# A change to a kernel

A Trainium2 kernel in Tile for eight cores. Each change is traced through the code before it is run; then its result is given, and at the end why.

## The inputs

From the reference program:

~~~python
D_MODEL = 1024
BATCH = 1
SEQ = 512
DEPTH = 2
GRID_W = 64
CTX_LEN = 256
HG_WIDTH = D_MODEL // 2
HG_HEADS = HG_WIDTH // 128
HG_DK = HG_WIDTH // HG_HEADS
HG_DV = HG_DK
ML_WIDTH = D_MODEL - HG_WIDTH
ML_HEADS = 4
ML_DK = ML_WIDTH // ML_HEADS // 2
ML_DV = ML_WIDTH // ML_HEADS
ML_CONV = 3
MIX_WIDTH = HG_WIDTH + ML_WIDTH
PROJ_DIM = 5 * HG_WIDTH + 2 * ML_HEADS * ML_DK + 2 * ML_WIDTH + 4 * ML_HEADS
CHUNK = 64
D_FF = 2816
N_EXPERTS = 8
TOP_K = 2
D_EXPERT = D_FF // TOP_K
DEEPNORM_ALPHA = (2 * DEPTH) ** 0.25
DEEPNORM_BETA = (8 * DEPTH) ** -0.25
LN_EPS = 1e-5
RMS_EPS = 1e-6
kernel_name = "hgrn2_mlstm_hybrid_dit_moe"
_drawn_inputs = setup_float32
def setup_float32(seed: int = 0) -> dict:
    key = jax.random.key(0)
    ks = jax.random.split(key, 24)
    nrm = jax.random.normal
    f32 = jnp.float32
    n_dense = (DEPTH + 1) // 2
    n_moe = DEPTH // 2
    d_in = D_MODEL ** -0.5
    ig_b = 0.1 * nrm(ks[10], (DEPTH, 2, 1, ML_HEADS), f32)
    fg_b = jnp.linspace(3.0, 6.0, ML_HEADS, dtype=f32) + 0.1 * nrm(ks[11], (DEPTH, 2, 1, ML_HEADS), f32)
    return {
        "x": nrm(ks[0], (BATCH, SEQ, D_MODEL), f32),
        "c": nrm(ks[1], (BATCH, D_MODEL), f32),
        "ctx": nrm(ks[2], (BATCH, CTX_LEN, D_MODEL), f32),
        "c_ctx": nrm(ks[3], (D_MODEL,), f32),
        "w_ada": 0.5 * d_in * nrm(ks[4], (DEPTH, D_MODEL, 6 * D_MODEL), f32),
        "b_ada": 0.02 * nrm(ks[5], (DEPTH, 6 * D_MODEL), f32),
        "w_in": d_in * nrm(ks[6], (DEPTH, D_MODEL, PROJ_DIM), f32),
        "ml_conv_w": (ML_CONV ** -0.5) * nrm(ks[7], (DEPTH, ML_CONV, 2 * ML_HEADS * ML_DK), f32),
        "ml_conv_b": 0.02 * nrm(ks[8], (DEPTH, 2 * ML_HEADS * ML_DK), f32),
        "hg_lower_bound": 0.1 * nrm(ks[9], (DEPTH, 2, HG_WIDTH), f32),
        "ml_gate_bias": jnp.concatenate([ig_b, fg_b], axis=2),
        "hg_norm": 1.0 + 0.05 * nrm(ks[12], (DEPTH, HG_HEADS, HG_DV), f32),
        "ml_norm": 1.0 + 0.05 * nrm(ks[13], (DEPTH, ML_HEADS, ML_DV), f32),
        "w_out": DEEPNORM_BETA * (MIX_WIDTH ** -0.5) * nrm(ks[14], (DEPTH, MIX_WIDTH, D_MODEL), f32),
        "ln_g": 1.0 + 0.05 * nrm(ks[15], (DEPTH, 2, D_MODEL), f32),
        "ln_b": 0.02 * nrm(ks[16], (DEPTH, 2, D_MODEL), f32),
        "ffn_w_gate_up": d_in * nrm(ks[17], (n_dense, D_MODEL, 2 * D_FF), f32),
        "ffn_w_down": DEEPNORM_BETA * (D_FF ** -0.5) * nrm(ks[18], (n_dense, D_FF, D_MODEL), f32),
        "router_w": d_in * nrm(ks[19], (n_moe, D_MODEL, N_EXPERTS), f32),
        "router_b": 0.01 * nrm(ks[20], (n_moe, N_EXPERTS), f32),
        "moe_w_gate_up": d_in * nrm(ks[21], (n_moe, N_EXPERTS, D_MODEL, 2 * D_EXPERT), f32),
        "moe_w_down": DEEPNORM_BETA * (D_EXPERT ** -0.5) * nrm(ks[22], (n_moe, N_EXPERTS, D_EXPERT, D_MODEL), f32),
    }
def setup_float32(seed=0):
    import zlib
    import numpy as np
    out = dict(_drawn_inputs(seed))
    spreads = {}
    factors = {'ctx': 6.237,
     'c_ctx': 4.363,
     'b_ada': 4.366,
     'ml_conv_b': 8.0,
     'hg_lower_bound': 23.779,
     'hg_norm': 8.0,
     'ml_norm': 8.0,
     'router_b': 47.431}
    for name, (base, spread) in spreads.items():
        noise = np.random.default_rng([zlib.crc32(name.encode()), seed]).standard_normal(out[name].shape)
        drawn = base * np.exp(spread * noise) if base else spread * noise
        out[name] = __import__('jax').numpy.asarray(drawn.astype(out[name].dtype))
    for name, factor in factors.items():
        out[name] = (out[name] * factor).astype(out[name].dtype)
    return out
def setup_inputs():
    return {k: jnp.asarray(v).astype(jnp.bfloat16) for k, v in setup_float32(0).items()}
~~~

## The kernel

This version passes the check below. Parts that the changes do not touch are left out, as marked.

~~~python
import contextlib
import ml_dtypes
import numpy as np
import concourse.bass as bass
import concourse.tile as tile
from concourse import mybir
F32 = mybir.dt.float32
BF = mybir.dt.bfloat16
U8 = mybir.dt.uint8
ALU = mybir.AluOpType
AF = mybir.ActivationFunctionType
RG = [list(range(8))]
# ... lines 13 to 15 left out
T = 768
LN32 = float(np.log(32.0))
MASKED = (1, 2, 4, 8)
SCAN = (
    """
ms K K2 f:0 f:1 F pp:1 O z c:0 q:0 w:0 q:1 w:1 proj:2:0 l0:0 proj:2:1 l0:1 L0 w:2 O2:1 O2:0 v:0
L:1 p:0 v:1 cv:0 vc:0 c:1
# ... lines 23 to 32 stand in the diff
L:1 p:0 v:1 cv:0 vc:0 c:1
L:2 p:1 v:2 vc:1 cv:1 c:2
# ... lines 35 to 43 stand in the diff
    mybir.EngineType.PE,
    mybir.EngineType.Activation,
    mybir.EngineType.DVE,
    mybir.EngineType.Pool,
    mybir.EngineType.SP,
# ... lines 49 to 59 left out
def _consts(nc):
# ... lines 61 to 63 left out
    for nts in ((0, 1), (2, 3, 4, 5)):
        for ab in range(2):
            for nt in nts:
                for q in range(8):
                    own[part, 16 * nt + 8 * ab + (7 - q if ab else q)] = 1.0
# ... lines 69 to 80 left out
    for h in MASKED + DIRECT:
        same = (i[:, None] // (2 * h)) == (i[None, :] // (2 * h))
        jf = (i[:, None] % (2 * h)) < h
        isec = (i[None, :] % (2 * h)) >= h
        masks.append((same & jf & isec).astype(np.uint8))
# ... lines 86 to 106 left out
def kernel(tc, ins, outs):
# ... lines 108 to 117 left out
    with es:
        P1 = es.enter_context(tc.tile_pool(name="consts", bufs=1))
        W = es.enter_context(tc.tile_pool(name="weights", bufs=1))
        FW = es.enter_context(tc.tile_pool(name="ffnw", bufs=7))
        A = es.enter_context(tc.tile_pool(name="acts", bufs=1))
        PS = es.enter_context(tc.tile_pool(name="psum", bufs=1, space=bass.MemoryType.PSUM))
        def ps(name):
            return PS.tile([128, 512], F32, name=name, tag="ps", bufs=5)
        def lv(name):
            return PS.tile([128, 512], F32, name=name, tag="lv", bufs=3)
        V, S, G, TE, SP = nc.vector, nc.scalar, nc.gpsimd, nc.tensor, nc.sync
        def mm(out, lhsT, rhs, start, stop, **kw):
            TE.matmul(out=out, lhsT=lhsT, rhs=rhs, start=start, stop=stop, **kw)
        def gate(dst, src):
            G.tensor_copy(dst, src)
# ... lines 133 to 135 left out
        def busy(n, w, p=None):
            p = lv("busy") if p is None else p
            for _ in range(n):
                mm(p[:, 0:w], onesb[:], onesb[:, 0:1].to_broadcast([128, w]), True, True)
        def vcopy(o, i):
            V.tensor_copy(o, i)
        def scopy(o, i):
            S.activation(o, i, AF.Copy)
        def chunk(name):
            return FW.tile([128, 6144], BF, name=name, tag="ch")
        vrA = P1.tile([28, 128], BF, name="vrA")
        SP.dma_start(out=vrA[8:16, :], in_=ins["c_ctx"][:].rearrange("(k p) -> k p", p=128))
        S.dma_start(out=vrA[0:8, :], in_=ins["c"][0].rearrange("(k p) -> k p", p=128))
        fx = P1.tile([128, 2, 128], BF, name="fx")
        SP.dma_start(out=fx[:], in_=c_fixed[:, :, :])
        S.dma_start(out=vrA[16:28, :], in_=ins["b_ada"][:, :].rearrange("l (k p) -> (l k) p", p=128))
# ... lines 152 to 159 left out
        S.dma_start(out=pm4[:], in_=c_perm[bass.ds(d, 1), :, :, :].rearrange("o p x f -> (o p) x f"))
        perms, idb, ownp = (pm4[:, 0, :], pm4[:, 1, :]), fx[:, 0, :], fx[:, 1, :]
        vrB = P1.tile([90, 128], BF, name="vrB")
        G.dma_start(out=vrB[0:32, :], in_=ins["ln_g"][:, :, :].rearrange("l i (k p) -> (l i k) p", p=128))
        G.dma_start(out=vrB[32:64, :], in_=ins["ln_b"][:, :, :].rearrange("l i (k p) -> (l i k) p", p=128))
        G.dma_start(out=vrB[64:72, :], in_=ins["hg_norm"][:, :, :].rearrange("l h p -> (l h) p"))
        G.dma_start(out=vrB[72:80, :], in_=ins["ml_norm"][:, :, :].rearrange("l h p -> (l h) p"))
        G.dma_start(out=vrB[80:82, :], in_=ins["hg_lower_bound"][:, 0, :])
        cw = ins["ml_conv_w"][:, :, :].rearrange("l t (s c) -> (l t) s c", s=2)
        cb = ins["ml_conv_b"][:, :].rearrange("l (s c) -> l s c", s=2)
        G.dma_start(out=vrB[82:88, :].rearrange("r (s c) -> r s c", s=2), in_=cw[:, :, bass.ds(64 * h, 64)])
        G.dma_start(out=vrB[88:90, :].rearrange("r (s c) -> r s c", s=2), in_=cb[:, :, bass.ds(64 * h, 64)])
        ds2 = P1.tile([128, 2], F32, name="ds2")
        G.dma_start(out=ds2[:], in_=c_dsel[bass.ds(d, 1), :, :].rearrange("o p f -> (o p) f"))
# ... lines 174 to 177 left out
        def load_a(l, after=None):
# ... lines 179 to 184 left out
        def load_b(l, wA, wV, after=None):
# ... lines 186 to 199 left out
        def load_g(l, after=None):
            w = ins["w_in"][l].rearrange("(k p) n -> p k n", p=128)
            wG = W.tile([128, 8, 2, 512], BF, name=f"wG{l}", tag="wG")
            if after is not None:
                gate(wG[0:1, 0, 0, 0:1], after)
            SP.dma_start(out=wG[:, :, 0, :], in_=w[:, :, 2048:2560])
            SP.dma_start(out=wG[:, :, 1, :], in_=w[:, :, 3600:4112])
            return wG
        def load_o(l):
            wO = W.tile([128, 8, 1024], BF, name=f"wO{l}", tag="wG")
# ... lines 210 to 215 left out
        def load_ffn(c, after=None):
            ch = chunk("ffc")
# ... lines 218 to 230 left out
        def warm(func, src):
            dm = A.tile([1, 1], F32, name="dm", tag="dm", bufs=4)
            S.activation(dm[:], src, func, bias=epsc[0:1, 0:1], scale=0.0)
# ... lines 234 to 272 left out
        with tc.collective(replica_groups=RG, shared_outs=[malls[0][:]], sems=1) as cc:
            (recv,) = cc.sems
            inc = cc.remote_dma_broadcast_einops(malls[0][:], mrow0[:], remote_sem=recv, repeat="R p f -> S p R f")
            lwa = load_a(0, mrow0[0:1, 0:1])
            cc.wait_inc(recv, inc, acquire=[malls[0][:]])
        cf = P1.tile([128, 385], F32, name="cf")
        G.dma_start(out=cf[:], in_=c_f32[:, :])
        idf, upper, negm = cf[:, 0:128], cf[:, 128:256], cf[:, 256:384]
        mk = P1.tile([128, 6, 128], U8, name="mk")
        G.dma_start(out=mk[:], in_=c_mask[:, :, :])
# ... lines 283 to 285 left out
        for name, nt in (("ctx", 2), ("x", 4)):
# ... lines 287 to 292 left out
        wG = load_g(0)
# ... lines 294 to 311 left out
        vc = P1.tile([128, 90], F32, name="vc")
        rwf = P1.tile([128, 8, 8], F32, name="rwf")
# ... lines 314 to 327 left out
        def tap_consts():
            for l in range(2):
                c0, c2 = vc[:, 82 + 3 * l : 83 + 3 * l], vc[:, 84 + 3 * l : 85 + 3 * l]
# ... lines 331 to 345 left out
        def own_tokens():
            for half in range(2):
                pxo = ps("pxo")
                for k in range(4):
                    mm(pxo[:, 96 * k : 96 * k + 96], xo[:, 512 * half + 128 * k : 512 * half + 128 * k + 128], ownp[0:96, 0:96], True, True)
                V.tensor_copy(xrt[:, 4 * half : 4 * half + 4, :], pxo[:, 0:384].rearrange("p (k t) -> p k t", k=4))
# ... lines 352 to 357 left out
        def lncol(l, i):
            o = (l * 2 + i) * 8
            return vc[:, o : o + 8], vc[:, 32 + o : 40 + o]
        gpr = {}
        def fold(l, i, l2, m_shift, m_scale):
            g, b = lncol(l, i)
            t = P1.tile([128, 2, 2, 8], F32, name=f"gpr{l}{i}")
            G.tensor_tensor(
                t[:, :, 0, :], modc[l2][:, :, 8 * m_scale : 8 * m_scale + 8], g.unsqueeze(1).to_broadcast([128, 2, 8]), ALU.mult
            )
            G.tensor_tensor(
                t[:, :, 1, :], modc[l2][:, :, 8 * m_scale : 8 * m_scale + 8], b.unsqueeze(1).to_broadcast([128, 2, 8]), ALU.mult
# ... lines 370 to 372 left out
        def layer_norm(xr, pv, l, m, i, nctx, ntok):
# ... lines 374 to 376 left out
            pst = ps("pst")
            for half in range(2):
                k0, k1 = 4 * half, 4 * half + 4
                if nctx:
                    V.tensor_tensor(u[:, k0:k1, 0:nctx], pv[half][:, :, 0:nctx], mbc(l, 1, m, k0, k1, nctx), ALU.mult)
                V.tensor_tensor(
                    u[:, k0:k1, nctx:ntok], pv[half][:, :, nctx:ntok], mbc(l, 0, m, k0, k1, ntok - nctx), ALU.mult
                )
                uv = u[:, k0:k1, 0:ntok]
                V.scalar_tensor_tensor(uv, xr[:, k0:k1, 0:ntok], ALPHA, uv, ALU.mult, ALU.add)
                G.tensor_copy(ub[:, k0:k1, 0:ntok], uv)
                S.activation(us[:, k0:k1, 0:ntok], uv, AF.Square)
            for half in range(2):
                for c, src in ((0, ub), (1, us)):
                    for k in range(4 * half, 4 * half + 4):
# ... lines 392 to 399 left out
            if i == 0:
                busy(8, 512)
            st3 = A.tile([128, 3, 96], F32, name="st3", tag="st3")
            mu, rs, t0 = (st3[:, x, 0:ntok] for x in range(3))
            V.tensor_scalar_mul(mu, pst[:, 0:ntok], 1.0 / 1024)
# ... lines 405 to 417 stand in the diff
            return nt
        def modulated(nt, l, i, nctx, ntok, dt, tag):
            hm = A.tile([128, 8, 96], dt, name="hm", tag=tag)
            t = gpr[l, i]
            def cols(c, x, k0, k1, n):
                return t[:, c, x, k0:k1].unsqueeze(2).to_broadcast([128, k1 - k0, n])
            if nctx:
                tmc = A.tile([128, 8, 32], F32, name="tmc", tag="ktok")
                G.tensor_tensor(tmc[:], nt[:, :, 0:nctx], cols(1, 0, 0, 8, nctx), ALU.mult)
                G.tensor_tensor(hm[:, :, 0:nctx], tmc[:], cols(1, 1, 0, 8, nctx), ALU.add)
            nx = ntok - nctx
            tmp = A.tile([128, 5, 64], F32, name="hmt", tag="sq", bufs=2)
            V.tensor_tensor(tmp[:], nt[:, 0:5, nctx:ntok], cols(0, 0, 0, 5, nx), ALU.mult)
            V.tensor_tensor(hm[:, 0:5, nctx:ntok], tmp[:], cols(0, 1, 0, 5, nx), ALU.add)
            for k in range(5, 8):
                S.activation(
                    hm[:, k, nctx:ntok],
                    nt[:, k, nctx:ntok],
# ... lines 436 to 440 left out
        def affine(nt, l, i, ntok):
            x2 = A.tile([128, 8, 96], F32, name="x2", tag="xres", bufs=2)
            g, b = lncol(l, i)
            xv = x2[:, :, 0:ntok]
            G.tensor_tensor(xv, nt[:, :, 0:ntok], g.unsqueeze(2).to_broadcast([128, 8, ntok]), ALU.mult)
            G.tensor_tensor(xv, xv, b.unsqueeze(2).to_broadcast([128, 8, ntok]), ALU.add)
            return x2
        xg = None
        for l in range(2):
# ... lines 450 to 457 left out
            if l == 1:
                hT = A.tile([128, 8, T], BF, name="hT", tag="hT")
            sh = {}
            src = xg if l else xt
            for i in range(2):
                sh["p", 0, i] = ps("pj")
            ph = {}
            def turn(k, part):
                a, b = ((0, 2), (2, 6))[part]
                p = ph[k, part] = (ps if part else lv)("ph")
# ... lines 468 to 504 left out
            Qf, Kf, f1, sgq = (scr[:, 768 * x : 768 * x + 768] for x in range(4))
            QB = [A.tile([128, T], BF, name=f"QB{x}", tag=f"QB{x}") for x in range(2)]
            KB = [A.tile([128, T], BF, name=f"KB{x}", tag=f"KB{x}") for x in range(2)]
            at = A.tile([128, 6, 128], BF, name="at", tag="at")
# ... lines 509 to 513 left out
            ab, lf, cs, Bc, ac, nac, fl = (g6[:, x, :] for x in range(7))
# ... lines 515 to 526 left out
            c0 = 128 * lt0
            def clear():
# ... lines 529 to 536 left out
            def proj(j, i, part=None):
# ... lines 538 to 543 left out
            def proj_both(j):
                for i in range(2):
                    sh["p", j, i] = ps("pj")
# ... lines 547 to 552 left out
            def feat_f(i):
                a, b = seg(i)
                S.activation(sgq[:, a:b], sh["p", 0, i][:, 0 : b - a], AF.Tanh, scale=0.5)
                V.tensor_scalar(Kf[:, a:b], sgq[:, a:b], kfc[:, l, 0:1], kfc[:, l, 1:2], ALU.mult, ALU.add)
                V.tensor_scalar(f1[:, a:b], sgq[:, a:b], kfc[:, l, 2:3], kfc[:, l, 3:4], ALU.mult, ALU.add)
                S.activation(KB[0][:, a:b], Kf[:, a:b], AF.Copy)
            def feat_q(i):
                a, b = seg(i)
                p = sh["p", 1, i]
                sq = A.tile([128, 384], F32, name="sq", tag="sq", bufs=2)
                S.activation(sq[:], p[:, 0 : b - a], AF.Tanh, scale=0.5)
                V.scalar_tensor_tensor(Qf[:, a:b], sq[:], 1.0, p[:, 0 : b - a], ALU.add, ALU.mult)
                S.activation(QB[0][:, a:b], Qf[:, a:b], AF.Copy)
            def fprod():
                fts = [f1]
                for x in range(7):
                    nb = T >> (x + 1)
# ... lines 570 to 572 left out
                    fts.append(fn)
                sh["ft"] = fts
            def halves(t, hh, half, start):
                return t[:, start:T].rearrange("p (b two e) -> p b two e", two=2, e=hh)[:, :, half, :]
            def update(x):
                if x == 1:
                    V.tensor_tensor(Qf[:, c0:T], Qf[:, c0:T], f1[:, c0:T], ALU.mult)
                    return
                hh = 1 << (x - 2)
                nb = T // (2 * hh)
                fv = sh["ft"][x - 2][:, 0 : 2 * nb].rearrange("p (b two) -> p b two", two=2)
                s0 = c0 // (2 * hh)
                qv = halves(Qf, hh, 1, c0)
                V.tensor_tensor(qv, qv, fv[:, s0:, 0].unsqueeze(2).to_broadcast([128, nb - s0, hh]), ALU.mult)
                kv = halves(Kf, hh, 0, 0)
                G.tensor_tensor(kv, kv, fv[:, :, 1].unsqueeze(2).to_broadcast([128, nb, hh]), ALU.mult)
            def casts(x):
                if x == 0:
                    return
                qb, kb = QB[x % 2], KB[x % 2]
                if x == 1:
                    S.activation(qb[:, c0:T], Qf[:, c0:T], AF.Copy)
                elif x == 8:
                    S.activation(kb[:, 0:640], Kf[:, 0:640], AF.Copy)
# ... lines 597 to 605 stand in the diff
                if g < 2 - len(GO):
                    return
                n = g - (2 - len(GO))
                (ga, gb_), pl = GO[n], sh["pl", 0][n]
                for lt in range(ga, gb_):
                    o, t0 = 128 * (lt - ga), 128 * lt
                    mm(pl[:, o : o + 128], KB[0][:, t0 : t0 + 128], QB[0][:, t0 : t0 + 128], True, True)
            def first_rest():
                update(1)
                merge(0)
            def levelmm(x):
                hh = 1 << max(x - 1, 0)
                qb, kb = QB[x % 2], KB[0 if x == 1 else x % 2]
                direct = hh in DIRECT
                if not direct or hh == DIRECT[0]:
                    sh["pl", x] = [lv("pl") for _ in GO]
                tiles = sh["pl", 5 if direct else x]
                for (ga, gb_), pl in zip(GO, tiles):
                    for lt in range(ga, gb_):
                        o, t0 = 128 * (lt - ga), 128 * lt
                        if hh in DIRECT[1:]:
                            for b in range(0, 128, 2 * hh):
                                mm(
                                    pl[b : b + hh, o + b + hh : o + b + 2 * hh],
                                    kb[:, t0 + b : t0 + b + hh],
                                    qb[:, t0 + b + hh : t0 + b + 2 * hh],
# ... lines 632 to 634 left out
                        else:
                            mm(pl[:, o : o + 128], kb[:, t0 : t0 + 128], qb[:, t0 : t0 + 128], True, True)
            def merge(x):
                for (ga, gb_), pl in zip(GO, sh["pl", x]):
                    n = gb_ - ga
                    V.copy_predicated(
                        at[:, ga:gb_, :],
                        mk[:, x, :].unsqueeze(1).to_broadcast([128, n, 128]),
                        pl[:, 0 : 128 * n].rearrange("p (n w) -> p n w", n=n),
                    )
            def level(x):
# ... lines 646 to 651 left out
            def gates_mm():
                pgz = ps("pgz")
# ... lines 654 to 657 left out
            def chain(x):
# ... lines 659 to 696 left out
            def logsig(x):
# ... lines 698 to 711 left out
            def chain_mm(x):
# ... lines 713 to 742 left out
            def maskrow(x):
# ... lines 744 to 751 left out
            def conv(i):
# ... lines 753 to 764 left out
            def conv_silu(i):
# ... lines 766 to 782 left out
            def kt(x):
# ... lines 784 to 788 left out
            def kv(x):
# ... lines 790 to 795 left out
            def stt(lt):
                st = sts[lt % 2]
# ... lines 798 to 819 left out
            def att_e(j):
                i0 = max(j, lt0) * 128
                wdt = T - i0
                if j < 2:
                    et = sh["et", j] = A.tile([128, T], F32, name="et", tag="et", bufs=2)
                else:
                    et = sh["et", j] = (sgq, zc[:, 0:512], zs[:, 0:384], zs[:, 384:768])[j - 2]
# ... lines 827 to 842 left out
                    V.tensor_tensor(mt[:, a:b], psj[:, 0 : b - a], sh["et", j][:, a:b], ALU.mult)
# ... lines 844 to 854 left out
            def att_n(x):
# ... lines 856 to 858 left out
                dn = A.tile([128, 2, 3], F32, name="dn", tag="dn", bufs=2)
                V.scalar_tensor_tensor(dn[:, 0, 0:n], pov[:, :, 128], -1.0, fl[:, ga:gb_], ALU.mult, ALU.max)
                V.tensor_tensor(dn[:, 0, 0:n], dn[:, 0, 0:n], pov[:, :, 128], ALU.max)
                V.reciprocal(dn[:, 1, 0:n], dn[:, 0, 0:n])
                V.tensor_tensor(
                    otok[:, ga:gb_, :], pov[:, :, 0:128], dn[:, 1, 0:n].unsqueeze(2).to_broadcast([128, n, 128]), ALU.mult
                )
                pt = sh["pt", x] = ps("pt")
                for i in range(ga, gb_):
                    mm(pt[:, 128 * (i - ga) : 128 * (i - ga) + 128], otok[:, i, :], idb, True, True)
            def att_ship(x):
                ship(sh["pt", x], 1, *GM[x], (scopy, vcopy))
            def og(y, part):
                if part == 0:
                    sh["pg", y] = ps("pg")
                pgv = sh["pg", y][:, 0:384].rearrange("p (m t) -> p m t", m=4)[:, :, 0:ntok]
                for m in (2 * part, 2 * part + 1):
                    for k in range(8):
                        mm(pgv[:, m, :], wG[:, k, y, 128 * m : 128 * m + 128], ho[:, k, 0:ntok], k == 0, k == 7)
            def og_act(y):
                pgv = sh["pg", y][:, 0:384].rearrange("p (m t) -> p m t", m=4)[:, :, 0:ntok]
                gv = gt[:, 4 * y : 4 * y + 4, 0:ntok]
                nb_ = hnorm[:, 8 * y + 4 * l : 8 * y + 4 * l + 4].unsqueeze(2).to_broadcast([128, 4, ntok])
# ... lines 882 to 893 left out
            def own2(c):
                if l == 0:
                    own_mod(c)
            def consts():
                if l == 0:
                    column_consts()
            def taps():
                if l == 0:
                    tap_consts()
            def consts2():
                if l == 0:
# ... lines 905 to 911 stand in the diff
            for step in SCAN[l].split():
                name, *args = step.split(":")
                ops[name](*(int(x) for x in args))
            warm(AF.Sqrt, snd[0:1, 0, 0:1])
            wO = load_o(l)
            rcv = A.tile([128, 8, 2 * ntok], BF, name="rcv", tag="et", bufs=2)
            with tc.collective(replica_groups=RG, shared_outs=[rcv[:]], sems=1) as cc:
                (recv,) = cc.sems
                inc = cc.remote_dma_broadcast_einops(rcv[:], snd[:], remote_sem=recv, rearrange="R p S f -> S p R f")
                cc.wait_inc(recv, inc, acquire=[rcv[:]])
# ... lines 922 to 928 left out
            for y in range(2):
                for a in range(2):
                    eng = V
                    for s, e in ((0, 2), (2, 6)) if l == 0 else ((0, 4),):
                        eng.tensor_tensor(
# ... lines 934 to 936 left out
            prc = ps("prc")
            for y in range(2):
                m0, m1 = 4 * y, 4 * y + 4
                S.activation(ysq[:, m0:m1, 0:ntok], y32[:, m0:m1, 0:ntok], AF.Square)
                for m in range(m0, m1):
                    mm(prc[0:ntok, m : m + 1], ysq[:, m, 0:ntok], onesb[:, 0:1], True, True)
            yg = A.tile([128, 8, 96], F32, name="yg", tag="t3b")
# ... lines 944 to 949 stand in the diff
            V.reciprocal(rsc[0:ntok, :], rsc[0:ntok, :])
            V.tensor_copy(rsh[0:ntok, 0, :], rsc[0:ntok, :])
            V.tensor_tensor(rsh[0:ntok, 1, :], rsc[0:ntok, :], rsh[0:ntok, 0, :], ALU.subtract)
            yb = A.tile([128, 8, 96], BF, name="yb", tag="at")
            for y in range(2):
                m0, m1 = 4 * y, 4 * y + 4
                pr = ps("pr")
                prv = pr[:, 0:384].rearrange("p (m t) -> p m t", m=4)[:, :, 0:ntok]
                for m in range(4):
                    for x in range(2):
                        mm(
                            prv[:, m, :],
                            rsh[0:ntok, x, m0 + m : m0 + m + 1].to_broadcast([ntok, 128]),
                            idb[0:ntok, 0:ntok],
# ... lines 964 to 967 left out
            pxs = [ps("px") for _ in range(2)]
# ... lines 969 to 981 left out
            nt = layer_norm(xres, pxv, l, 2, 0, nctx, ntok)
            if l == 0:
                h2 = modulated(nt, 0, 0, nctx, ntok, BF, "ho")
                pfo = [ps("pfo") for _ in range(2)]
                pfv = [p[:, 0:384].rearrange("p (m t) -> p m t", m=4) for p in pfo]
                acts = {}
                def up(c):
# ... lines 989 to 995 left out
                    sl = A.tile([128, 2, 96], F32, name="sl", tag="sl", bufs=2)
                    S.activation(sl[:], pguv[:, 0], AF.Tanh, scale=0.5)
                    ac2 = A.tile([128, 2, 96], BF, name="ac2", tag="ac2", bufs=2)
# ... lines 999 to 1014 left out
                x1 = affine(nt, 0, 0, ntok)
                lwa = load_a(1, x1[0:1, 0, 0:1])
                load_b(1, *lwa)
                for c in range(1, 11):
                    up(c)
                    down(c - 1)
                    if c == 1:
                        mown1 = sh["mrow1"]
                        with tc.collective(replica_groups=RG, shared_outs=[malls[1][:]], sems=1) as cc:
                            (recv,) = cc.sems
                            inc = cc.remote_dma_broadcast_einops(
                                malls[1][:], mown1[:], remote_sem=recv, repeat="R p f -> S p R f"
                            )
                            cc.wait_inc(recv, inc, acquire=[malls[1][:]])
                    if c == 8:
                        mods_recv(1)
                        fold(0, 1, 1, 0, 1)
                        fold(1, 0, 1, 3, 4)
                warm(AF.Sqrt, acts[10][0:1, 0, 0:1])
                down(10)
                nt = layer_norm(x1[:], pfv, 0, 5, 1, nctx, ntok)
# ... lines 1036 to 1056 stand in the diff
                for c in range(6):
# ... lines 1058 to 1064 stand in the diff
                    SP.dma_start(out=gu[:, :, 1, 0:wdt], in_=msrc[:, :, 1408 + 256 * c : 1408 + 256 * c + wdt])
                    SP.dma_start(out=wd[:, 0 : wdt // 128, :], in_=mdsrc[:, 2 * c : 2 * c + wdt // 128, :])
                    moe.append((gu, wd))
            else:
                h4 = modulated(nt, 1, 0, 0, 64, F32, "gt")
# ... lines 1070 to 1084 stand in the diff
                V.max(t8[:], lg[:])
                nsum = A.tile([64, 1], F32, name="nsum", tag="nsum")
                V.scalar_tensor_tensor(nsum[:], t8[:, 0:1], -1.0, t8[:, 1:2], ALU.mult, ALU.subtract)
                V.tensor_scalar_mul(nsum[:], nsum[:], 0.5)
                cb_ = A.tile([64, 8], F32, name="cb_", tag="cb_")
# ... lines 1090 to 1096 left out
                hs = big[:, 4096:6144].rearrange("p (k n) -> p k n", k=8)
# ... lines 1098 to 1101 left out
                with tc.collective(replica_groups=RG, shared_outs=[hg_, cg[:]], sems=2) as cc:
                    r0, r1 = cc.sems
                    pat = dict(repeat="R (t p) f -> S (R p) t f", sizes={"t": 4, "p": 16})
                    i0 = cc.remote_dma_broadcast_einops(hg_[:, :, 0:512], hsend[:, 0:512], remote_sem=r0, **pat)
                    i1 = cc.remote_dma_broadcast_einops(cg[:], cb_[:], remote_sem=r1, **pat)
                    i0 += cc.remote_dma_broadcast_einops(hg_[:, :, 512:1024], hsend[:, 512:1024], remote_sem=r0, **pat)
                    cc.wait_inc(r1, i1, acquire=[cg[:]])
                    cc.wait_inc(r0, i0, acquire=[hg_])
                V.tensor_tensor(cg[:], cg[:], selt[:].unsqueeze(1).to_broadcast([128, 4, 8]), ALU.mult)
# ... lines 1111 to 1113 left out
                mskb = A.tile([128, 4], BF, name="mskb", tag="mskb")
                V.tensor_single_scalar(mskb[:], wtk, 0.0, ALU.is_gt)
                psl = ps("psl")
                mm(psl[:, 0:4], upb[:], mskb[:], True, False, skip_group_check=True)
                for t in range(3):
# ... lines 1119 to 1125 stand in the diff
                whl = A.tile([128, 2, 4], BF, name="whl", tag="whl")
                V.tensor_copy(whl[:, 0, :], wtk)
                V.tensor_tensor(whl[:, 1, :], wtk, whl[:, 0, :], ALU.subtract)
                moh = [W.tile([128, 8, 4, 64], BF, name="mo", tag=t_) for t_ in ("wG", "wA")]
                def moe_block(s0, ns):
                    nst = ns // 128
                    oh = A.tile([128, 4, ns], BF, name="oh", tag="et", bufs=2)
                    for t in range(4):
                        V.tensor_scalar(oh[:, t, :], iota[:, s0 : s0 + ns], slot[:, t : t + 1], 1.0, ALU.is_equal, ALU.mult)
                    for kk in range(4):
                        pg = lv("pgh")
                        for k in (2 * kk, 2 * kk + 1):
                            o = ns * (k % 2)
                            for t in range(4):
                                mm(pg[:, o : o + ns], hg_[:, t, 128 * k : 128 * k + 128], oh[:, t, :], t == 0, t == 3)
# ... lines 1141 to 1165 stand in the diff
                        c0 = 128 * (m % 2)
                        pg = lv("pgm")
                        for g in range(2):
                            for k in range(8):
                                mm(pg[:, ns * g : ns * g + ns], gu[:, k, g, c0 : c0 + 128], hs[:, k, 0:ns], k == 0, k == 7)
                        sl = A.tile([128, 256], F32, name="slm", tag="sq", bufs=2)
# ... lines 1172 to 1174 left out
                    def edown(m):
                        _, wd = moe[m // 2]
                        for st in range(nst):
                            for f in range(2):
                                if m == 0:
                                    pds_[st, f] = ps("pdn")
                                mm(
                                    pds_[st, f][:],
                                    actm[:, m, 128 * st : 128 * st + 128],
                                    wd[:, m % 2, 512 * f : 512 * f + 512],
                                    m == 0,
# ... lines 1186 to 1191 stand in the diff
                    edown(10)
                    for st in range(nst):
                        S.activation(ysl[:, st, 0:512], pds_[st, 0][:], AF.Copy, scale=wsl[:, st : st + 1])
                        V.tensor_scalar_mul(ysl[:, st, 512:1024], pds_[st, 1][:], wsl[:, st : st + 1])
                    for f in range(8):
                        pd = lv("pso")
                        for st in range(nst):
                            mm(pd[:], ysl[:, st, 128 * f : 128 * f + 128], oht[:, st, :], st == 0, st == nst - 1)
                        pdv = pd[:].rearrange("p (t r q) -> p r t q", t=4, r=8)
                        mv = moh[f // 4][:, :, f % 4, :].rearrange("p r (t q) -> p r t q", t=4)
                        if s0 == 0:
                            (scopy if f % 2 else vcopy)(mv, pdv)
                        else:
                            V.tensor_tensor(mv, mv, pdv, ALU.add)
                moe_block(0, 256)
                nsel = nc.values_load(cnt[0:1, 0:1], min_val=0, max_val=512)
                with tc.If(nsel > 256):
# ... lines 1209 to 1214 stand in the diff
                with tc.collective(replica_groups=RG, shared_outs=rsv, shared_ins=mov, sems=2) as cc:
                    inc = [
                        cc.remote_dma_broadcast_einops(
                            rsv[x], mov[x], remote_sem=cc.sems[x], reduce="R p (S e) -> S p e", op=ALU.add
# ... lines 1219 to 1221 left out
                    for x in range(2):
                        cc.wait_inc(cc.sems[x], inc[x], acquire=[rsv[x]], acquire_for_writing=[mov[x]])
                nt = layer_norm(x1[:], [rsum[:, 0:4, :], rsum[:, 4:8, :]], 1, 5, 1, 0, 64)
# ... lines 1225 to 1227 left out
                ntv = nt[:, :, 0:64].rearrange("p k (t a q) -> p k a t q", a=2, q=8)
                xsend = A.tile([64, 1024], BF, name="xsendf", tag="xo")
                xf = A.tile([128, 4, 1024], BF, name="xf", tag="hT")
                halves_ = [slice(0, 512), slice(512, 1024)]
                with tc.collective(replica_groups=RG, shared_outs=[xf[:]], sems=2) as cc:
                    incs = []
                    for half in range(2):
                        ptk = ps("ptkf")
                        for k in range(4 * half, 4 * half + 4):
# ... lines 1237 to 1239 left out
                        for k in range(4 * half, 4 * half + 4):
                            mm(ptk[0:64, 128 * (k % 4) : 128 * (k % 4) + 128], xb[:, k, :], idb, True, True)
                        fs = halves_[half]
                        (vcopy if half else scopy)(xsend[:, fs], ptk[0:64, :])
                        inc = 0
                        for a in range(2):
                            inc += cc.remote_dma_broadcast_einops(
                                xf[64 * a : 64 * a + 64, :, fs],
                                xsend[32 * a : 32 * a + 32, fs],
                                remote_sem=cc.sems[half],
                                repeat="R (t q) f -> S (R q) t f",
                                sizes={"t": 4, "q": 8},
                            )
                        incs.append(inc)
                    ov = out[0].rearrange("(t p) f -> p t f", p=128)
                    for half in range(2):
                        fs = halves_[half]
                        cc.wait_inc(cc.sems[half], incs[half], acquire=[xf[:, :, fs]])
                        SP.dma_start(out=ov[0:64, :, fs], in_=xf[0:64, :, fs])
                        for r, eng in enumerate((S, G, SP, S, G, SP, S, G)):
                            eng.dma_start(
                                out=ov[120 - 8 * r : 128 - 8 * r, :, fs], in_=xf[64 + 8 * r : 72 + 8 * r, :, fs]
                            )
~~~

## The check

Each version is built for the chip and then run in the instruction-level simulator with its race detector on. The run must end, and the outputs must be finite and agree with the reference within bounds. A version can fail by a data race, a semaphore race, a deadlock, NaN or inf, wrong values, a read of memory that it has not written, or a refusal by the build. The simulator fills memory that was never written with NaN and refuses most reads of bytes that still belong to an earlier tile. Tile gives a tile its slot at its first write; tiles of one tag take their slots in the order in which the code first writes them, while other ready work may be reordered; a deadlock over slots is found when the kernel is built.

## Change 1, to the kernel above

~~~diff
--- before.py
+++ after.py
@@ -23,10 +23,10 @@
 L:2 p:1 v:2 vc:1 cv:1 c:2
 L:3 p:2 v:3 vc:2 cs:0 c:3
 L:4 p:3 v:4 vc:3 cs:1 c:4
-L:5 p:4 k:0 v:5 vc:4 c:5 kc:0 K3
-L:6 k:1 vc:5 kc:1 mr:0 g:0:0 g:0:1 e:0
-L:7 g:1:0 s:0 mr:1 g:1:1 e:1 ga:0
-L:8 s:1 e:2 kt:0 kt:1 qc ga:1 s:2 kv:0 kv:1 st:0 st:1 e:3 hi:0 hi:1 s:3 st:2 e:4 o:0 st:3 s:4 e:5 st:4 s:5 hs:0 hs:1 n:0 hx:0 o:1 hx:1 n:1 x:0 x:1 M
+L:5 p:4 k:0 v:5 vc:4 c:5 kc:0
+L:6 k:1 vc:5 mr:0 kc:1 g:0:0 mr:1
+L:7 e:0 s:0 g:0:1 e:1 s:1
+L:8 e:2 g:1:0 s:2 kt:0 kt:1 qc e:3 g:1:1 kv:0 kv:1 st:0 st:1 s:3 e:4 hi:0 hi:1 st:2 st:3 s:4 e:5 st:4 o:0 s:5 hs:0 hs:1 o:1 hx:0 n:0 hx:1 n:1 x:0 x:1 M Z K3 ga:0 ga:1
 """,
     """
 ms f:0 f:1 F pp:1 z c:0 q:0 w:0 q:1 w:1 proj:2:0 l0:0 proj:2:1 l0:1 L0 w:2 v:0
@@ -35,9 +35,9 @@
 L:3 p:2 v:3 vc:2 cs:0 c:3
 L:4 p:3 v:4 vc:3 cs:1 c:4
 L:5 p:4 k:0 v:5 vc:4 c:5 kc:0
-L:6 k:1 vc:5 kc:1 mr:0 g:0:0 g:0:1 e:0
-L:7 g:1:0 s:0 mr:1 g:1:1 e:1 ga:0
-L:8 s:1 e:2 kt:0 kt:1 qc ga:1 s:2 kv:0 kv:1 st:0 st:1 e:3 hi:0 hi:1 s:3 st:2 e:4 o:0 st:3 s:4 e:5 st:4 s:5 hs:0 hs:1 n:0 hx:0 o:1 hx:1 n:1 x:0 x:1 M
+L:6 k:1 vc:5 mr:0 kc:1 g:0:0 mr:1
+L:7 e:0 s:0 g:0:1 e:1 s:1
+L:8 e:2 g:1:0 s:2 kt:0 kt:1 qc e:3 g:1:1 kv:0 kv:1 st:0 st:1 s:3 e:4 hi:0 hi:1 st:2 st:3 s:4 e:5 st:4 o:0 s:5 hs:0 hs:1 o:1 hx:0 n:0 hx:1 n:1 x:0 x:1 M Z K3 ga:0 ga:1
 """,
 )
 ORDERED = {
@@ -405,13 +405,20 @@
             V.tensor_tensor(t0, mu, mu, ALU.mult)
             V.scalar_tensor_tensor(t0, pst[:, 128 : 128 + ntok], 1.0 / 1024, t0, ALU.mult, ALU.subtract)
             S.activation(t0, t0, AF.Sqrt, bias=epsc[:, 0:1])
-            V.reciprocal(rs, t0)
             if (l, i) != (1, 1):
                 warm(AF.Tanh, t0[0:1, 0:1])
             nt = A.tile([128, 8, 96], F32, name="nt", tag="t3b")
-            for k0, k1, eng in ((0, 3, V), (3, 6, V), (6, 8, G)):
-                nv = nt[:, k0:k1, 0:ntok]
-                eng.tensor_tensor(nv, u[:, k0:k1, 0:ntok], mu.unsqueeze(1).to_broadcast([128, k1 - k0, ntok]), ALU.subtract)
+            def center(k0, k1, eng):
+                eng.tensor_tensor(
+                    nt[:, k0:k1, 0:ntok],
+                    u[:, k0:k1, 0:ntok],
+                    mu.unsqueeze(1).to_broadcast([128, k1 - k0, ntok]),
+                    ALU.subtract,
+                )
+            center(6, 8, G)
+            center(0, 3, V)
+            V.reciprocal(rs, t0)
+            center(3, 6, V)
             for k0, k1, eng in ((0, 3, V), (3, 6, V), (6, 8, G)):
                 nv = nt[:, k0:k1, 0:ntok]
                 eng.tensor_tensor(nv, nv, rs.unsqueeze(1).to_broadcast([128, k1 - k0, ntok]), ALU.mult)
@@ -597,9 +604,14 @@
                 else:
                     hh = 1 << (x - 1)
                     S.activation(halves(qb, hh, 1, c0), halves(Qf, hh, 1, c0), AF.Copy)
-                    S.activation(halves(kb, hh, 0, c0), halves(Kf, hh, 0, c0), AF.Copy)
+                    if x >= 6:
+                        G.tensor_copy(halves(kb, hh, 0, c0), halves(Kf, hh, 0, c0))
+                    else:
+                        S.activation(halves(kb, hh, 0, c0), halves(Kf, hh, 0, c0), AF.Copy)
             def qcast():
-                S.activation(QB[0][:, c0:T], Qf[:, c0:T], AF.Copy)
+                G.tensor_copy(QB[0][:, c0:T], Qf[:, c0:T])
+            def idle():
+                busy(6, 512)
             def first_mm(g):
                 if g == 0:
                     sh["pl", 0] = [lv("pl") for _ in GO]
@@ -905,7 +917,7 @@
                     late_consts()
                     fold(0, 0, 0, 3, 4)
             ops = dict(
-                proj=proj, f=feat_f, q=feat_q, F=fprod, L=level, z=gates_mm, ms=clear, c=chain, p=chain_mm, K=consts, K2=taps, K3=consts2, l0=first_mm, L0=first_rest, qc=qcast, O2=own2, w=logsig, pp=proj_both, mr=maskrow, cv=conv, cs=conv_silu,
+                proj=proj, f=feat_f, q=feat_q, F=fprod, L=level, z=gates_mm, ms=clear, c=chain, p=chain_mm, K=consts, K2=taps, K3=consts2, l0=first_mm, L0=first_rest, qc=qcast, Z=idle, O2=own2, w=logsig, pp=proj_both, mr=maskrow, cv=conv, cs=conv_silu,
                 k=kshift, kc=kshift_copy, v=vals, vc=vals_copy, kt=kt, kv=kv, st=stt, hi=hg_in, hs=hg_state, hx=hg_ship,
                 e=att_e, s=att_s, o=att_o, n=att_n, x=att_ship, g=og, ga=og_act, M=mods1, O=own,
             )
@@ -944,6 +956,7 @@
             for y in range(2):
                 m0, m1 = 4 * y, 4 * y + 4
                 V.tensor_tensor(yg[:, m0:m1, 0:ntok], y32[:, m0:m1, 0:ntok], gt[:, m0:m1, 0:ntok], ALU.mult)
+            busy(2, 512)
             rsc = A.tile([96, 8], F32, name="rsc", tag="rsc")
             rsh = A.tile([96, 2, 8], BF, name="rsh", tag="rsh")
             S.activation(rsc[0:ntok, :], prc[0:ntok, 0:8], AF.Sqrt, bias=epsc[0:ntok, 1:2], scale=1.0 / 128)
@@ -1036,21 +1049,30 @@
                 hb = modulated(nt, 0, 1, nctx, ntok, BF, "ho")
                 x2 = affine(nt, 0, 1, ntok)
                 xsend = A.tile([96, 1024], BF, name="xsend", tag="xo")
-                for half in range(2):
-                    ptk = ps("ptk")
-                    for k in range(4):
-                        mm(ptk[0:96, 128 * k : 128 * k + 128], hb[:, 4 * half + k, :], idb, True, True)
-                    (vcopy if half else scopy)(xsend[:, 512 * half : 512 * half + 512], ptk[0:96, :])
                 xg = A.tile([128, 6, 1024], BF, name="xg", tag="xt")
-                with tc.collective(replica_groups=RG, shared_outs=[xg[:]], sems=1) as cc:
-                    (recv,) = cc.sems
-                    inc = cc.remote_dma_broadcast_einops(
-                        xg[:], xsend[:], remote_sem=recv, repeat="R (t p) f -> S (R p) t f", sizes={"t": 6, "p": 16}
-                    )
-                    cc.wait_inc(recv, inc, acquire=[xg[:]])
+                with tc.collective(replica_groups=RG, shared_outs=[xg[:]], sems=2) as cc:
+                    incs = []
+                    for half in range(2):
+                        fs = slice(512 * half, 512 * half + 512)
+                        ptk = ps("ptk")
+                        for k in range(4):
+                            mm(ptk[0:96, 128 * k : 128 * k + 128], hb[:, 4 * half + k, :], idb, True, True)
+                        (vcopy if half else scopy)(xsend[:, fs], ptk[0:96, :])
+                        incs.append(
+                            cc.remote_dma_broadcast_einops(
+                                xg[:, :, fs],
+                                xsend[:, fs],
+                                remote_sem=cc.sems[half],
+                                repeat="R (t p) f -> S (R p) t f",
+                                sizes={"t": 6, "p": 16},
+                            )
+                        )
+                    for half in range(2):
+                        fs = slice(512 * half, 512 * half + 512)
+                        cc.wait_inc(cc.sems[half], incs[half], acquire=[xg[:, :, fs]])
                 ho = hb[:, :, 32:96]
                 xres = x2[:, :, 32:96]
-                wG = load_g(1, xg[0:1, 0, 0:1])
+                wG = load_g(1, xg[0:1, 0, 512:513])
                 moe = []
                 msrc = ins["moe_w_gate_up"][0, 0].rearrange("(k p) n -> p k n", p=128)
                 mdsrc = ins["moe_w_down"][0, 0].rearrange("(k p) n -> p k n", p=128)
@@ -1058,7 +1080,7 @@
                     wdt = 256 if c < 5 else 128
                     ch = chunk("moc")
                     if c == 0:
-                        gate(ch[0:1, 0:1], xg[0:1, 0, 0:1])
+                        gate(ch[0:1, 0:1], xg[0:1, 0, 512:513])
                     gu = ch[:, 0:4096].rearrange("p (k g n) -> p k g n", k=8, g=2)
                     wd = ch[:, 4096:6144].rearrange("p (k n) -> p k n", k=2)
                     SP.dma_start(out=gu[:, :, 0, 0:wdt], in_=msrc[:, :, 256 * c : 256 * c + wdt])
@@ -1070,15 +1092,15 @@
                 x1 = affine(nt, 1, 0, 64)
                 h4b = A.tile([128, 8, 64], BF, name="h4b", tag="ho")
                 V.tensor_copy(h4b[:], h4[:, :, 0:64])
+                plg = ps("plg")
+                for k in range(8):
+                    mm(plg[0:64, 0:8], h4[:, k, 0:64], rwf[:, k, :], k == 0, k == 7)
                 hsend = A.tile([64, 1024], BF, name="hsend", tag="xo")
                 for half in range(2):
                     ptk = ps("ptkm")
                     for k in range(4):
                         mm(ptk[0:64, 128 * k : 128 * k + 128], h4b[:, 4 * half + k, :], idb, True, True)
-                    (vcopy if half else scopy)(hsend[:, 512 * half : 512 * half + 512], ptk[0:64, :])
-                plg = ps("plg")
-                for k in range(8):
-                    mm(plg[0:64, 0:8], h4[:, k, 0:64], rwf[:, k, :], k == 0, k == 7)
+                    scopy(hsend[:, 512 * half : 512 * half + 512], ptk[0:64, :])
                 lg = A.tile([64, 8], F32, name="lg", tag="lg")
                 V.tensor_tensor(lg[:], plg[0:64, 0:8], rb[0:64, :], ALU.add)
                 t8 = A.tile([64, 8], F32, name="t8", tag="t8")
@@ -1119,7 +1141,7 @@
                     mm(psl[:, t + 1 : 4], onesb[:], mskb[:, t : t + 1].to_broadcast([128, 3 - t]), False, t == 2, skip_group_check=True)
                 for t in range(4):
                     mm(psl[:, 4:5], onesb[:], mskb[:, t : t + 1], False, t == 3, skip_group_check=True)
-                busy(7, 512)
+                busy(3, 512)
                 V.tensor_tensor(slot, psl[:, 0:4], mskb[:], ALU.mult)
                 cnt = A.tile([1, 1], mybir.dt.int32, name="cnt", tag="cnt")
                 V.tensor_copy(cnt[:], psl[0:1, 4:5])
@@ -1141,25 +1163,6 @@
                         (scopy if kk % 2 else vcopy)(
                             hs[:, 2 * kk : 2 * kk + 2, 0:ns], pg[:, 0 : 2 * ns].rearrange("p (k n) -> p k n", k=2)
                         )
-                    oht = A.tile([128, 2, 512], BF, name="oht", tag="et", bufs=2)
-                    pw = ps("pw")
-                    for st in range(nst):
-                        for t in range(4):
-                            for x in range(2):
-                                mm(
-                                    pw[:, st : st + 1],
-                                    oh[:, t, 128 * st : 128 * st + 128],
-                                    whl[:, x, t : t + 1],
-                                    t == 0 and x == 0,
-                                    t == 3 and x == 1,
-                                )
-                    wsl = A.tile([128, 2], F32, name="wsl", tag="wsl")
-                    V.tensor_copy(wsl[:, 0:nst], pw[:, 0:nst])
-                    for st in range(nst):
-                        pt = ps("pot")
-                        for t in range(4):
-                            mm(pt[:, 128 * t : 128 * t + 128], oh[:, t, 128 * st : 128 * st + 128], idb, True, True)
-                        scopy(oht[:, st, :], pt[:])
                     pds_ = {}
                     def eup(m):
                         gu, _ = moe[m // 2]
@@ -1186,6 +1189,25 @@
                                     m == 10,
                                 )
                     eup(0)
+                    oht = A.tile([128, 2, 512], BF, name="oht", tag="et", bufs=2)
+                    pw = ps("pw")
+                    for st in range(nst):
+                        for t in range(4):
+                            for x in range(2):
+                                mm(
+                                    pw[:, st : st + 1],
+                                    oh[:, t, 128 * st : 128 * st + 128],
+                                    whl[:, x, t : t + 1],
+                                    t == 0 and x == 0,
+                                    t == 3 and x == 1,
+                                )
+                    wsl = A.tile([128, 2], F32, name="wsl", tag="wsl")
+                    V.tensor_copy(wsl[:, 0:nst], pw[:, 0:nst])
+                    for st in range(nst):
+                        pt = ps("pot")
+                        for t in range(4):
+                            mm(pt[:, 128 * t : 128 * t + 128], oh[:, t, 128 * st : 128 * st + 128], idb, True, True)
+                        scopy(oht[:, st, :], pt[:])
                     for m in range(1, 11):
                         eup(m)
                         edown(m - 1)
@@ -1209,6 +1231,7 @@
                     moe_block(256, 128)
                     with tc.If(nsel > 384):
                         moe_block(384, 128)
+                warm(AF.Sqrt, moh[0][0:1, 0, 0, 0:1])
                 rsum = A.tile([128, 8, 64], BF, name="rsum", tag="at")
                 rsv = [rsum[:, 4 * x : 4 * x + 4, :].rearrange("p k t -> p (k t)") for x in range(2)]
                 mov = [m_[:].rearrange("p r k t -> p (r k t)") for m_ in moh]
~~~

### Trace

1. The diff in order.
   - SCAN, both layers: `mr:1` moves up to L:6, `g` is split, `ga:0 ga:1` go last, and `Z K3` follow `M`. This touches `ps` tiles `pg`, the `lv` tag and gate tile `gt`.
   - `layer_norm`: `center` puts the Pool piece first and `V.reciprocal` between the two DVE pieces.
   - `casts` for x >= 6 and `qcast` go to Pool, on `KB` and `QB[0]`.
   - `idle` is added, and a `busy(2, 512)` before `rsc`.
   - The `xg` exchange is split into two column halves with two semaphores; gates read column 512.
   - `plg` moves before `ptkm`, and both copies go to ScalarE.
   - `busy(7)` becomes `busy(3)`.
   - `oht`, `pw` and `wsl` move after `eup(0)`.
   - A `warm(AF.Sqrt, moh[0]...)` is added.

2. SCAN names. Could a step run before its data? `g:0:0` still precedes `g:0:1`, which needs `sh["pg", 0]` set at part 0; `g:1:0` likewise precedes `g:1:1`. Both `ga` follow their `g` steps. `Z` is added to `ops` as `idle`, defined beside `qcast`. In layer 1 the added `K3` calls `consts2`, which opens with `if l == 0`, so it does nothing there.

3. `K3` late in layer 0. `late_consts()` and `fold(0, 0, 0, 3, 4)` were traced at L:5 and now follow `M Z`. Who reads their results between? `gpr[0, 0]` is read by `modulated(nt, 0, 0, ...)`, far later. `og_act` reads `hnorm`, but both `ga` stand after `K3`. The body of `late_consts` is left out; layer 0's only printed use of `wtk`, `rb` or router data comes in layer 1. No printed line reads an absent name.

4. Attention steps. `e:0 s:0 e:1 s:1 e:2 s:2 e:3 s:3 e:4 s:4 e:5 s:5` keeps each `e:j` before `s:j`. For j = 0 and 1 the two `et` tiles fill `bufs=2`; `sh["et", 2]` is `sgq`, last used by `feat_f`. For j = 3, `zc[:, 0:512]` is overwritten at `e:3`, after `kt:0 kt:1 qc`, as formerly. For j = 4, `zs` is overwritten after both `kc`. `mr:1` now precedes every `e`, so no mask row is late.

5. States. `st = sts[lt % 2]` has two buffers. The old sequence is `st:0 st:1 hi:0 hi:1 st:2 st:3 st:4 hs:0 hs:1`, and the new one keeps it with `st:2 st:3` adjacent. `o:0` falls after `s:4`, and `o:1` after `s:5`; neither loses a producer.

6. PSUM slots. Tag `ps` has 5 slots. `pg` 0 is written at L:6 and `pg` 1 in L:8; both are released only by the final `ga` steps, leaving 3. Can the rest need more? At `o:0` a `pov` is live. At `o:1` there are two. `n:0` writes `pt` 0, reaching 3 with both `pov` if `pov` is in `ps`; its first DVE operations read `pov` 0 and free it before `n:1` writes `pt` 1. Then `pov` 1, `pt` 0 and `pt` 1 make 3, plus 2, which is 5. `x:0 x:1` free the `pt` pair by ScalarE and DVE copies, which wait on PE work already issued.

7. The bodies of `hg_in`, `hg_state` and `hg_ship` are left out. If their tiles sat in `ps` from `hi` to `hx`, `o:1` could stall at a full tag; would that be a cycle? `hx:0`'s copy needs matmuls issued at `hs`, before `o:1`, so a plain evacuation would drain. The printed lines show tightness but no cycle. This place stays the least certain.

8. The `lv` tag has 3 slots. `idle` takes one after `M`, when level tiles have been merged, and issues six matmuls of 512 columns: 512 fp32, one 2 KiB bank, as the Trainium skill's PSUM page allows. Nothing reads it. `busy(2, 512)` before `rsc` likewise takes a free `lv` slot while `prc` is in `ps`.

9. `center`. Pool writes `nt[:, 6:8]` from `u` and `mu`, all SBUF, so the PSUM prohibition for GpSimd does not bite. Pieces 0:3, 3:6 and 6:8 cover all 8 columns. The multiply by `rs` follows the reciprocal in the text, so Tile orders it. `t0` is complete by the Sqrt activation before `V.reciprocal`.

10. Pool casts. x = 6 and 7 reach the branch, since x = 8 has its own `elif`. With x = 6, hh = 32: Pool copies the fp32 half blocks of `Kf` into bf16 `KB[0]`. `Kf` is updated on Pool too, partition for partition, so each Q7 core reads its own 16 partitions. The next update's write after the read and the matmul's read of `KB` are tracked. `qcast` reads `Qf` and writes `QB[0]`, both SBUF, after the level matmuls are traced.

11. The split exchange. Half 0 sends `xsend[:, 0:512]` to `xg[:, :, 0:512]` on `cc.sems[0]`; half 1 uses 512:1024 on `cc.sems[1]`. Could one wait pass on the other's arrivals? Each half has its own semaphore and count. Does the copy into half 1 race with half 0's send? The columns are disjoint. Both waits acquire their halves, and the later gates read column 512, covered by the second acquire. `hb` is complete before the transposes into `ptk`, which use two `ps` slots.

12. `plg` first. `h4` and `rwf` are both fp32; the accumulation has start at k = 0 and stop at k = 7, in its own bank. It stays live with the two `ptkm`: 3 of 5. `hsend` is written in both halves by ScalarE before its sends.

13. `oht` after `eup(0)`. `oh` and then `oht` take the two `et` slots in the same order; `eup` draws on `lv` and `sq`. `pw` and two `pot` tiles are evacuated before the four `pdn` tiles of `edown(0)` need four of five; their evacuations depend only on earlier PE work. `wsl` and `oht` are first read after `edown(10)`.

14. `warm` reads `moh[0][0:1, 0, 0, 0:1]`, legal for shape [128, 8, 4, 64], written by the f = 0 copy in block 0. `scale=0.0` on a finite value gives a finite unread `dm`. The collective only reads it too. `busy(3)` merely shortens filler.

15. Weighing: values are the same arithmetic in another order, and no new read precedes its writer. The riskiest item is `pg` held across the attention tail, where the printed count reaches five of five but drains through `V.scalar_tensor_tensor`...`otok` in `n:0` and `att_ship`. The riskiest new access, the half exchange, closes with `cc.wait_inc(cc.sems[half], incs[half], acquire=[xg[:, :, fs]])`. The forecast is a pass, with a slot deadlock as the remaining doubt.

Verdict before the run: it passes the check (chance of passing: 75 in 100).

### Result

The version passed the check.

## Why change 1 passed

A near version deadlocked:

~~~text
concourse.bass_interp.DeadlockException: Deadlock detected!
Tile wsl_3450 (needed by I-3373, BassTileConditionalBlock from kernel.py::1232) is waiting for a slot of tag 'wsl' (without tag= or offset=, a tile's tag is its name) of pool 'acts' (bufs=1); all of that tag's slots are held by wsl_3051.
If the tiles on a line above must be live at the same time, raise bufs= for their tag or give some of them another tag.
Core 0, ins I-4064, InstActivation from kernel.py::233 deadlocked waiting for instruction I-3373, BassTileConditionalBlock from kernel.py::1232 to start in instruction I-4064
[cut]
~~~

From that version to this one:

~~~diff
--- before.py
+++ after.py
@@ -1150,5 +1150,4 @@
                 V.tensor_tensor(whl[:, 1, :], wtk, whl[:, 0, :], ALU.subtract)
                 moh = [W.tile([128, 8, 4, 64], BF, name="mo", tag=t_) for t_ in ("wG", "wA")]
-                wsl_ = []
                 def moe_block(s0, ns):
                     nst = ns // 128
@@ -1204,5 +1203,4 @@
                                 )
                     wsl = A.tile([128, 2], F32, name="wsl", tag="wsl")
-                    wsl_.append(wsl)
                     V.tensor_copy(wsl[:, 0:nst], pw[:, 0:nst])
                     for st in range(nst):
@@ -1234,5 +1232,5 @@
                     with tc.If(nsel > 384):
                         moe_block(384, 128)
-                warm(AF.Sqrt, wsl_[0][0:1, 0:1])
+                warm(AF.Sqrt, moh[0][0:1, 0, 0, 0:1])
                 rsum = A.tile([128, 8, 64], BF, name="rsum", tag="at")
                 rsv = [rsum[:, 4 * x : 4 * x + 4, :].rearrange("p k t -> p (k t)") for x in range(2)]
~~~

The easiest place to break was the added `warm(AF.Sqrt, ...)`, which stands after the `tc.If(nsel > 256)` arms and reads a tile made before them.

In the near version it read `wsl_[0][0:1, 0:1]`, the first block's `wsl`. That read kept the tile alive until after the conditional. Each later `moe_block` in the arms writes a new `wsl` of the same tag in `acts` with `bufs=1`. The message shows the loop: `wsl_3450`, needed by conditional block I-3373, waits for the slot held by `wsl_3051`, while activation I-4064, the one in `warm`, waits for I-3373.

This version reads `moh[0][0:1, 0, 0, 0:1]`. `moh` is made once, outside `moe_block`; the arms update it in place with `V.tensor_tensor(mv, mv, pdv, ALU.add)` and ask for no further `mo` tile. The last printed reads of the first `wsl` are then the `ysl` scalings in `moe_block(0, 256)`, so its slot is free before the arms.

The deciding rule, from the message and the code: a tile made before a conditional and read by an instruction that waits for that conditional holds its slot through it, so with `bufs=1` no arm may need another tile of that tag. The build found the near version's cycle, so that version gave no program to run.

On a chip. No chip run of this version is shown, and a pass in the simulator leaves that open.

The trace in hindsight. The forecast was right. Step 14 decides the case, and closes only half of it: it finds the writer and shape of `moh[0]` and that the collective "only reads it too", but does not ask which slot a read after the `tc.If` keeps held. Step 13 places `wsl` correctly but does not count its single slot across blocks. Step 15 ranks `pg` across the attention tail as the riskiest item, whereas the near version broke at the `warm` operand.

The counts in steps 6 and 15 are one too high: the matmuls into `pt` read `otok`, whose write is the last read of that group's `pov`, so `pov` 0 is done before `pt` 0 is written and `pov` 1 before `pt` 1, and with the two `pg` the printed count reaches four of five. Steps 3, 6 and 7 lean on left-out lines: `late_consts`, the tag of `pov`, and the bodies of `hg_in`, `hg_state` and `hg_ship`. The pass settles the doubt of steps 6 and 7 for the build's slot check.

To carry over. When a change adds a read after a conditional of a tile made before it, check whether an arm makes another tile of that tag: with `bufs=1` it gets no slot while the first is still held.
